# A change to a kernel

A Trainium2 kernel in Tile. Each change is traced through the code before it is run; then its result is given, and at the end why.

## The inputs

From the reference program:

~~~python
D_MODEL = 1024
BATCH = 1
SEQ = 2048
DEPTH = 1
MIX_WIDTH = D_MODEL
HEAD_DIM = 64
ATTN_WIDTH = MIX_WIDTH // 2
N_Q_HEADS = ATTN_WIDTH // HEAD_DIM
N_KV_HEADS = 2
KV_WIDTH = N_KV_HEADS * HEAD_DIM
TOK_WIDTH = MIX_WIDTH - ATTN_WIDTH
N_TOK_HEADS = TOK_WIDTH // HEAD_DIM
N_IN = ATTN_WIDTH + 2 * KV_WIDTH + 2 * TOK_WIDTH
CHUNK = 128
Q_BLOCK = 128
GRID_W = 64
ROPE_THETA = 10000.0
D_FF = 2816
CONV_W = 3
N_MOD = 6
EPS = 1e-6
kernel_name = "hybrid_attn_gmlp_convffn_encoder_layer"
_drawn_inputs = setup_inputs
def setup_inputs(seed: int = 0) -> dict:
    key = jax.random.key(seed)
    ks = jax.random.split(key, 24)
    f32 = jnp.float32
    L, D = DEPTH, D_MODEL
    def nrm(k, shape, scale):
        return jax.random.normal(k, shape, f32) * scale
    def gain(k, shape):
        return 1.0 + 0.05 * jax.random.normal(k, shape, f32)
    return {
        "x": nrm(ks[0], (BATCH, SEQ, D), 1.0),
        "c": nrm(ks[1], (BATCH, D), 1.0),
        "w_ada": nrm(ks[2], (L, D, N_MOD * D), 0.5 * D ** -0.5),
        "b_ada": nrm(ks[3], (L, N_MOD * D), 0.01),
        "g_norm1": gain(ks[4], (L, D)),
        "w_in": nrm(ks[5], (L, D, N_IN), D ** -0.5),
        "g_q": gain(ks[6], (L, HEAD_DIM)),
        "g_k": gain(ks[7], (L, HEAD_DIM)),
        "g_tok_v": gain(ks[8], (L, HEAD_DIM)),
        "w_s": nrm(ks[9], (L, N_TOK_HEADS, CHUNK, CHUNK), CHUNK ** -0.5),
        "b_s": 1.0 + nrm(ks[10], (L, N_TOK_HEADS, CHUNK), 0.01),
        "g_attn_out": gain(ks[11], (L, ATTN_WIDTH)),
        "g_tok_out": gain(ks[12], (L, TOK_WIDTH)),
        "w_out": nrm(ks[13], (L, MIX_WIDTH, D), MIX_WIDTH ** -0.5),
        "g_norm2": gain(ks[14], (L, D)),
        "w_up": nrm(ks[15], (L, D, 2 * D_FF), D ** -0.5),
        "w_conv": nrm(ks[16], (L, CONV_W, 2 * D_FF), CONV_W ** -0.5),
        "b_conv": nrm(ks[17], (L, 2 * D_FF), 0.01),
        "w_down": nrm(ks[18], (L, D_FF, D), D_FF ** -0.5),
        "g_final": gain(ks[19], (D,)),
    }
def setup_inputs(seed=0):
    import zlib
    import numpy as np
    out = dict(_drawn_inputs(seed))
    spreads = {}
    factors = {'b_ada': 3.893,
     'g_norm1': 4.34,
     'g_q': 8.0,
     'g_k': 8.0,
     'g_tok_v': 8.0,
     'b_s': 8.0,
     'g_attn_out': 5.425,
     'g_tok_out': 5.475,
     'g_norm2': 4.156,
     'b_conv': 8.0}
    for name, (base, spread) in spreads.items():
        noise = np.random.default_rng([zlib.crc32(name.encode()), seed]).standard_normal(out[name].shape)
        drawn = base * np.exp(spread * noise) if base else spread * noise
        out[name] = __import__('jax').numpy.asarray(drawn.astype(out[name].dtype))
    for name, factor in factors.items():
        out[name] = (out[name] * factor).astype(out[name].dtype)
    return out
~~~

## The kernel

This version passes the check below. Parts that the changes do not touch are left out, as marked.

~~~python
from contextlib import ExitStack
import concourse.bass as bass
import concourse.tile as tile
from concourse import mybir
from concourse.masks import make_identity
from concourse._compat import with_exitstack
F32 = mybir.dt.float32
F32R = mybir.dt.float32r
AF = mybir.ActivationFunctionType
ALU = mybir.AluOpType
AX = mybir.AxisListType
PSUM = bass.MemoryType.PSUM
DRAM = bass.MemoryType.DRAM
P = 128
S = 2048
D = 1024
NT = S // P
KT = D // P
NH = 8
NKV = 2
HD = 64
QB = 512
NB = S // QB
TPB = QB // P
HB = 256
NSB = S // HB
TPH = HB // P
QKV = 768
# ... lines 29 to 34 stand in the diff
SCALE = HD ** -0.5
V_C, V_BADA, V_G1, V_G2, V_GMIX, V_WCONV, V_BCONV, V_BS = 0, 8, 56, 64, 72, 80, 212, 256
NV = 264
R_GF, R_BG1, R_BG2, R_GQK, R_GV = 0, 1024, 2048, 3072, 3712
NR = 4224
@with_exitstack
def tile_encoder_layer(
    ctx: ExitStack,
    tc: tile.TileContext,
# ... lines 44 to 52 left out
    rope: bass.AP,
    out: bass.AP,
):
    nc = tc.nc
    const = ctx.enter_context(tc.tile_pool(name="const", bufs=1))
    dram = ctx.enter_context(tc.tile_pool(name="dram", bufs=1, space=DRAM))
    ident = const.tile([P, P], F32, name="ident")
    make_identity(nc, ident)
    ones = const.tile([P, P], F32, name="ones")
# ... lines 62 to 67 stand in the diff
    ql_d = [dram.tile([P, 4, QB], F32, name=f"ql_d{b}") for b in range(NB)]
    kh_d = dram.tile([P, S], F32, name="kh_d")
    kl_d = dram.tile([P, S], F32, name="kl_d")
    v_d = dram.tile([P, NT, NKV, 2 * HD], F32, name="v_d")
    gu_d = dram.tile([P, NT, 512], F32, name="gu_d")
    gv_d = dram.tile([P, NT, 512], F32, name="gv_d")
    tok_d = dram.tile([P, NT, 512], F32, name="tok_d")
    x2_d = dram.tile([P, NT, D], F32, name="x2_d")
    xn_d = [dram.tile([P, KT, HALF], F32, name=f"xn_d{h}") for h in range(NHALF)]
    g_d = dram.tile([NJ, P, S], F32, name="g_d")
    def rms_factor(pool, ss, n, width, name, bufs=None):
        r = pool.tile([P, n], F32, name=name, bufs=bufs)
        nc.gpsimd.tensor_scalar(out=r, in0=ss, scalar1=1.0 / width, scalar2=EPS, op0=ALU.mult, op1=ALU.add)
        nc.gpsimd.tensor_tensor(out=r, in0=r, in1=mhalf[:, 0:n], op=ALU.pow)
        return r
    def matmul3(ps, ah, al, bh, bl, first, last):
        nc.tensor.matmul(ps, lhsT=ah, rhs=bh, start=first, stop=False)
        nc.tensor.matmul(ps, lhsT=ah, rhs=bl, start=False, stop=False)
        nc.tensor.matmul(ps, lhsT=al, rhs=bh, start=False, stop=last)
    silu_c = const.tile([P, KT], F32, name="silu_c")
    nc.scalar.activation(out=silu_c, in_=vec[:, V_C:V_C + KT], func=AF.Silu)
    gate1_d = dram.tile([P, D], F32, name="gate1_d")
    gate2_d = dram.tile([P, D], F32, name="gate2_d")
    def ada_columns(lo, n, accs, wa_tile):
        w_ = n // len(accs)
        for kt in range(KT):
            w = wa_tile()
            nc.sync.dma_start(out=w[:, 0:n], in_=w_ada[kt * P:(kt + 1) * P, lo:lo + n])
            for c, acc in enumerate(accs):
                wc = w[:, c * w_:(c + 1) * w_]
                if kt == 0:
                    nc.vector.tensor_scalar(out=acc, in0=wc, scalar1=silu_c[:, 0:1], scalar2=None, op0=ALU.mult)
                else:
                    nc.vector.scalar_tensor_tensor(
                        out=acc, in0=wc, scalar=silu_c[:, kt:kt + 1], in1=acc, op0=ALU.mult, op1=ALU.add)
            yield
    def ada_to_partitions(ps, accs, lo, name):
        m, per = KT, KT // len(accs)
        for j in range(m):
            acc = accs[j // per]
            nc.tensor.matmul(ps[:, j:j + 1], lhsT=acc[:, (j % per) * P:(j % per + 1) * P], rhs=ones[:, 0:1],
                             start=True, stop=True)
        o = const.tile([P, m], F32, name=name)
        nc.vector.tensor_tensor(out=o, in0=ps[:, 0:m], in1=vec[:, V_BADA + lo // P:V_BADA + lo // P + m], op=ALU.add)
        return o
    def gains(mod_sc, g_at, name):
        o = const.tile([P, KT], F32, name=name)
        nc.vector.scalar_tensor_tensor(
            out=o, in0=mod_sc, scalar=1.0, in1=vec[:, g_at:g_at + KT], op0=ALU.add, op1=ALU.mult)
# ... lines 117 to 122 stand in the diff
    pps = p1.enter_context(tc.tile_pool(name="pps1", bufs=2, space=PSUM))
    def load_x(sb):
        xs = []
        for i in range(TPH):
            t = sb * TPH + i
            xt = wk.tile([P, D], F32, name="xt", tag="xt", bufs=4)
            nc.sync.dma_start(out=xt, in_=x[t * P:(t + 1) * P, :])
            xs.append(xt)
        return xs
    def wa_tile():
        return wk.tile([P, D], F32, name="wa", tag="xt", bufs=4)
    accs = [wk.tile([P, 512], F32, name=f"acc_c{c}", tag="qkA") for c in range(2)]
    for _ in ada_columns(D, D, accs, wa_tile):
# ... lines 136 to 139 left out
    for _ in ada_columns(0, D, accs, wa_tile):
        pass
    b1 = ada_to_partitions(pps.tile([P, 512], F32, name="ps_s1", tag="tp"), accs, 0, "b1")
    xs = load_x(0)
    wAh, wAl, wBh, wBl = [], [], [], []
    def split_weights(pool, kt, lo, n, tag, hs, ls):
        raw = wk.tile([P, D], F32, name=f"raw{tag}{kt}", tag="xt", bufs=4)
# ... lines 147 to 149 left out
        nc.scalar.copy(out=h, in_=raw[:, 0:n])
# ... lines 151 to 153 left out
    for kt in range(KT):
# ... lines 155 to 159 left out
    def norm_x(xs):
        ss = wk.tile([P, TPH], F32, name="ssx")
        for i in range(TPH):
            junk = wk.tile([P, D], mybir.dt.bfloat16, name="junk", tag="h32")
            nc.scalar.activation(out=junk, in_=xs[i], func=AF.Square, accum_out=ss[:, i:i + 1])
        r = rms_factor(wk, ss, TPH, D, "rx")
        for i in range(TPH):
            nc.vector.tensor_scalar(out=xs[i], in0=xs[i], scalar1=r[:, i:i + 1], scalar2=None, op0=ALU.mult)
    def h_pair(sb, xs, kp):
        tp = pps.tile([P, 2, HB], F32, name="tpx", tag="tp")
        h32 = wk.tile([P, 2, HB], F32, name="h32", tag="h32")
        for k in range(2):
            kt = 2 * kp + k
            for i in range(TPH):
                nc.tensor.transpose(out=tp[:, k, i * P:(i + 1) * P], in_=xs[i][:, kt * P:(kt + 1) * P], identity=ident)
            nc.scalar.activation(out=h32[:, k, :], in_=tp[:, k, :], func=AF.Identity, scale=s1[:, kt:kt + 1],
                                 bias=b1[:, kt:kt + 1])
        h = wk.tile([P, 2, HB], F32R, name=f"Hh{sb}_{kp}", tag="Hh", bufs=8)
        l = wk.tile([P, 2, HB], F32R, name=f"Hl{sb}_{kp}", tag="Hl", bufs=8)
        nc.scalar.copy(out=h, in_=h32)
        nc.vector.tensor_tensor(out=l, in0=h32, in1=h.bitcast(F32), op=ALU.subtract)
        return h, l
    def project(ps, H, i, wh, wl, lo, hi):
        tok = slice(i * P, (i + 1) * P)
        for kt in range(KT):
            h, l = H[kt // 2]
            matmul3(ps[:, lo:hi], h[:, kt % 2, tok], l[:, kt % 2, tok], wh[kt][:, lo:hi], wl[kt][:, lo:hi],
                    kt == 0, kt == KT - 1)
# ... lines 188 to 201 left out
        nc.scalar.copy(out=vt[:, :, HD:2 * HD], in_=vps)
# ... lines 203 to 218 left out
    def qk_transposes(t, qk):
        b, c = t // TPB, slice((t % TPB) * P, (t % TPB + 1) * P)
        tp = pps.tile([P, 512], F32, name="tpq", tag="tp")
# ... lines 222 to 226 left out
        nc.scalar.copy(out=qh, in_=tv)
# ... lines 228 to 230 left out
        tk = pps.tile([P, 512], F32, name="tpk", tag="tp")
# ... lines 232 to 234 left out
        nc.scalar.copy(out=kh, in_=tk[:, 0:P])
# ... lines 236 to 238 left out
    def z_post(t, ps):
        v = wk.tile([P, 512], F32, name="v")
        nc.scalar.activation(out=v, in_=ps[:, 512:1024], func=AF.Gelu_apprx_tanh)
        u = wk.tile([P, 512], F32, name="u")
        nc.scalar.activation(out=u, in_=ps[:, 0:512], func=AF.Gelu_apprx_tanh)
        nc.sync.dma_start(out=gu_d[:, t], in_=u)
        sq = wk.tile([P, 512], F32, name="sqv", tag="qkA")
        nc.scalar.activation(out=sq, in_=v, func=AF.Square)
        s8 = wk.tile([P, NH], F32, name="s8")
        nc.vector.tensor_reduce(out=s8, in_=sq.rearrange("p (h d) -> p h d", d=HD), axis=AX.X, op=ALU.add)
        r8 = rms_factor(wk, s8, NH, HD, "r8")
        v3 = v.rearrange("p (h d) -> p h d", d=HD)
# ... lines 251 to 308 stand in the diff
        nc.sync.dma_start(out=K1[i][HD:P, :].bitcast(F32), in_=kl_d[hd, :])
        nc.sync.dma_start(out=K2[i][0:HD, :].bitcast(F32), in_=kh_d[hd, :])
        nc.vector.tensor_scalar(
            out=K2[i][HD:HD + 1, :].rearrange("p (a q) -> p a q", q=P),
            in0=ones[HD:HD + 1, :].unsqueeze(1).broadcast_to([1, NT, P]),
            scalar1=-1.0, scalar2=None, op0=ALU.mult)
# ... lines 315 to 321 stand in the diff
            nc.sync.dma_start(out=ws_raw, in_=w_sT)
            wsh = ep.tile([P, NH, P], F32R, name="wsh", bufs=1)
            wsl = ep.tile([P, NH, P], F32R, name="wsl", bufs=1)
            nc.scalar.copy(out=wsh, in_=ws_raw)
            nc.vector.tensor_tensor(out=wsl, in0=ws_raw, in1=wsh.bitcast(F32), op=ALU.subtract)
            yield
            for sb in range(NSB):
                ts = slice(sb * TPH, (sb + 1) * TPH)
# ... lines 330 to 338 left out
                for q in range(2):
                    tp = ps_m.tile([P, 4, TPH, HD], F32, name="tpe", tag="m")
# ... lines 341 to 344 left out
                    for k in range(4):
                        hd = 4 * q + k
                        hs = slice(hd * HD, (hd + 1) * HD)
                        nc.vector.scalar_tensor_tensor(
                            out=u[:, :, hs], in0=tp[:, k], scalar=vec[:, V_BS + hd:V_BS + hd + 1], in1=u[:, :, hs],
                            op0=ALU.add, op1=ALU.mult)
                    yield
                ss = ep.tile([P, TPH], F32, name="sst")
                for i in range(TPH):
                    junk = ep.tile([P, 512], mybir.dt.bfloat16, name="junkt", bufs=1)
# ... lines 355 to 387 stand in the diff
        wo = p2.enter_context(tc.tile_pool(name="wo", bufs=1))
        mods["gate1"] = wo.tile([P, D], F32, name="gate1")
        nc.sync.dma_start(out=mods["gate1"], in_=gate1_d)
        for kt in range(KT):
            raw = wk.tile([P, D], F32, name=f"rawo{kt}", tag="x2")
# ... lines 393 to 484 stand in the diff
            nc.tensor.transpose(out=tp[:, c * P:(c + 1) * P], in_=src[:, c * P:(c + 1) * P], identity=ident)
        h = wk.tile([P, 512], F32R, name="mh", bufs=2)
        l = wk.tile([P, 512], F32R, name="ml", bufs=2)
# ... lines 488 to 551 stand in the diff
            if prev is not None:
                next(prev, None)
            max_piece(n + 1, kt)
            due += steps / (7.0 * NT)
            while due >= 1.0:
                next(filler, None)
                due -= 1.0
        max_finish(n + 1)
        prev = cur
        if hq == NH - 1:
            for _ in filler:
# ... lines 563 to 601 stand in the diff
                y = wk.tile([P, HALF + 2], F32, name=f"y{ab}")
                cy = carry[:, ch, :]
                nc.scalar.activation(out=y[:, 1:HALF + 1], in_=z, func=AF.Identity, scale=w[1],
                                     bias=vec[:, V_BCONV + ch:V_BCONV + ch + 1])
                nc.vector.scalar_tensor_tensor(out=y[:, 2:HALF + 1], in0=z[:, 0:HALF - 1], scalar=w[0],
                                               in1=y[:, 2:HALF + 1], op0=ALU.mult, op1=ALU.add)
                if hf:
                    nc.gpsimd.tensor_tensor(out=y[:, 1:2], in0=y[:, 1:2], in1=cy[:, 1:2], op=ALU.add)
# ... lines 610 to 612 left out
                else:
                    nc.vector.scalar_tensor_tensor(out=y[:, 1:HALF], in0=z[:, 1:HALF], scalar=w[2],
                                                   in1=y[:, 1:HALF], op0=ALU.mult, op1=ALU.add)
                    nc.scalar.mul(cy[:, 1:2], z[:, HALF - 1:HALF], w[0])
                    nc.gpsimd.tensor_scalar(out=cy[:, 0:1], in0=y[:, HALF:HALF + 1], scalar1=1.0, scalar2=None,
                                            op0=ALU.mult)
                ys.append(y)
            lo, hi = (0, HALF + 1) if hf else (1, HALF)
            g = wk.tile([P, HALF + 2], F32, name="g")
            nc.scalar.activation(out=g[:, lo:hi], in_=ys[0][:, lo:hi], func=AF.Silu)
            nc.vector.tensor_tensor(out=g[:, lo:hi], in0=g[:, lo:hi], in1=ys[1][:, lo:hi], op=ALU.mult)
            t0 = hf * HALF - 1 + lo
            nc.sync.dma_start(out=g_d[j, :, t0:t0 + hi - lo], in_=g[:, lo:hi])
    p3.close()
    p4 = ExitStack()
    wk = p4.enter_context(tc.tile_pool(name="wk4", bufs=2))
    ps_y = p4.enter_context(tc.tile_pool(name="ps_y", bufs=1, space=PSUM))
    gate2 = wk.tile([P, D], F32, name="gate2", bufs=1)
    nc.sync.dma_start(out=gate2, in_=gate2_d)
    g_f = wk.tile([P, D], F32, name="g_f", bufs=1)
# ... lines 633 to 657 stand in the diff
            o = wk.tile([P, D], F32, name="o", bufs=3)
            for c in range(2):
                cs = slice(c * 512, (c + 1) * 512)
                nc.vector.tensor_tensor(out=o[:, cs], in0=ys[i][c], in1=gate2[:, cs], op=ALU.mult)
            nc.vector.tensor_tensor(out=o, in0=o, in1=x2, op=ALU.add)
            so = wk.tile([P, 1], F32, name="so")
            nc.scalar.activation(out=x2, in_=o, func=AF.Square, accum_out=so)
            ro = rms_factor(wk, so, 1, D, "ro")
# ... lines 666 to 668 left out
def _layout(inputs):
# ... lines 670 to 679 left out
    ], axis=1)
    b_ada = a["b_ada"][0]
    rows = np.concatenate([
# ... lines 683 to 688 left out
    ac = (pos % 64).astype(f32)[:, None] * inv[None, :]
    cos = np.concatenate([np.cos(ar), np.cos(ar), np.cos(ac), np.cos(ac)], axis=1)
    sin = np.concatenate([-np.sin(ar), np.sin(ar), -np.sin(ac), np.sin(ac)], axis=1)
    rope = np.stack([cos, sin]).astype(f32).reshape(2, NT, P, HD).transpose(2, 0, 1, 3)
# ... lines 693 to 699 left out
def _build(arrays):
    import concourse.bacc as bacc
    nc = bacc.Bacc("TRN2", target_bir_lowering=False, num_devices=1)
    args = [nc.dram_tensor(k, v.shape, mybir.dt.from_np(v.dtype), kind="ExternalInput").ap() for k, v in arrays.items()]
    args.append(nc.dram_tensor("out_0_dram", (S, D), F32, kind="ExternalOutput").ap())
# ... lines 705 to 713 left out
~~~

## The check

Each version is built for the chip and then run in the instruction-level simulator with its race detector on. The run must end, and the outputs must be finite and agree with the reference within bounds. A version can fail by a data race, a semaphore race, a deadlock, NaN or inf, wrong values, a read of memory that it has not written, or a refusal by the build. The simulator fills memory that was never written with NaN and refuses most reads of bytes that still belong to an earlier tile. Tile gives a tile its slot at its first write; tiles of one tag take their slots in the order in which the code first writes them, while other ready work may be reordered; a deadlock over slots is found when the kernel is built.

## Change 1, to the kernel above

~~~diff
--- before.py
+++ after.py
@@ -29,6 +29,7 @@
 NZ = 1024
 FF = 2816
 NJ = FF // P
+JT = 5
 HALF = 1024
 NHALF = S // HALF
 EPS = 1e-6
@@ -62,6 +63,12 @@
     nc.vector.memset(ones, 1.0)
     mhalf = const.tile([P, 16], F32, name="mhalf")
     nc.vector.memset(mhalf, -0.5)
+    fold = const.tile([P, HD], F32, name="fold")
+    nc.gpsimd.tensor_copy(out=fold[0:HD, :], in_=ident[0:HD, 0:HD])
+    nc.gpsimd.tensor_copy(out=fold[HD:P, :], in_=ident[HD:P, HD:P])
+    sum_cols = const.tile([P, HD + 2], F32R, name="sum_cols")
+    nc.vector.tensor_scalar(out=sum_cols[:, 0:HD], in0=ones[:, 0:HD], scalar1=0.0, scalar2=None, op0=ALU.mult)
+    nc.vector.tensor_copy(out=sum_cols[:, HD:HD + 2], in_=ones[:, 0:2])
     vec = const.tile([P, NV], F32, name="vec")
     nc.sync.dma_start(out=vec, in_=vecs)
     qh_d = [dram.tile([P, 4, QB], F32, name=f"qh_d{b}") for b in range(NB)]
@@ -117,6 +124,7 @@
         return o
     pr = ExitStack()
     wA = pr.enter_context(tc.tile_pool(name="wA", bufs=1, side="right"))
+    ps_m = ctx.enter_context(tc.tile_pool(name="ps_m", bufs=2, space=PSUM, side="right"))
     p1 = ExitStack()
     wB = p1.enter_context(tc.tile_pool(name="wB", bufs=1))
     wk = p1.enter_context(tc.tile_pool(name="wk1", bufs=2))
@@ -251,58 +259,86 @@
         nc.vector.tensor_tensor(out=v3, in0=v3, in1=r8.unsqueeze(2).broadcast_to([P, NH, HD]), op=ALU.mult)
         nc.gpsimd.tensor_tensor(out=v, in0=v, in1=g_v, op=ALU.mult)
         nc.sync.dma_start(out=gv_d[:, t], in_=v)
+    mods = {k: const.tile([P, KT], F32, name=f"mod_{k}") for k in ("b2", "c2")}
+    def ada_background():
+        for dst, lo, r_at in (("gate1", 2 * D, R_BG1), ("b2", 3 * D, None), ("c2", 4 * D, None)):
+            for half in range(2):
+                cl = lo + half * 512
+                acc = wk.tile([P, 512], F32, name="bacc", bufs=1)
+                def wa():
+                    return wk.tile([P, 512], F32, name="bwa", bufs=1)
+                yield from ada_columns(cl, 512, [acc], wa)
+                ps = pps.tile([P, 512], F32, name="psb", tag="tp")
+                if r_at is not None:
+                    g = wa()
+                    nc.sync.dma_start(out=g, in_=rows[r_at + half * 512:r_at + (half + 1) * 512].partition_broadcast(P))
+                    nc.tensor.matmul(ps, lhsT=ones, rhs=acc, start=True, stop=True)
+                    nc.vector.tensor_tensor(out=g, in0=ps, in1=g, op=ALU.add)
+                    nc.sync.dma_start(out=gate1_d[:, half * 512:(half + 1) * 512], in_=g)
+                else:
+                    for j in range(4):
+                        nc.tensor.matmul(ps[:, j:j + 1], lhsT=acc[:, j * P:(j + 1) * P], rhs=ones[:, 0:1],
+                                         start=True, stop=True)
+                    at = V_BADA + cl // P
+                    nc.vector.tensor_tensor(out=mods[dst][:, half * 4:half * 4 + 4], in0=ps[:, 0:4],
+                                            in1=vec[:, at:at + 4], op=ALU.add)
+                yield
+        mods["s2"] = gains(mods["c2"], V_G2, "s2")
+    background = ada_background()
+    ready = []
+    ropes = {}
+    def qkv_tile(t, H):
+        sb, i = divmod(t, TPH)
+        if i == 0:
+            ropes[sb] = wk.tile([P, 2, TPH, HD], F32, name="rope_sb")
+            nc.sync.dma_start(out=ropes[sb], in_=rope[:, :, sb * TPH:(sb + 1) * TPH, :])
+        ps = pps.tile([P, 1024], F32, name="psA", tag="big")
+        project(ps, H, i, wAh, wAl, 0, 512)
+        project(ps, H, i, wAh, wAl, 512, QKV)
+        if ready:
+            qk_transposes(*ready.pop())
+        ready.append((t, qkv_post(t, ps, ropes[sb])))
+        next(background, None)
+        next(background, None)
+    def z_tile(t, H):
+        ps = pps.tile([P, 1024], F32, name="psB", tag="big")
+        project(ps, H, t % TPH, wBh, wBl, 512, 1024)
+        if ready:
+            qk_transposes(*ready.pop())
+        project(ps, H, t % TPH, wBh, wBl, 0, 512)
+        z_post(t, ps)
+        next(background, None)
+        next(background, None)
     norm_x(xs)
     H = [h_pair(0, xs, kp) for kp in range(KT // 2)]
     xs = load_x(1)
     for kt in range(KT):
         split_weights(wB, kt, QKV, NZ, "wB", wBh, wBl)
-    ready = []
-    for sb in range(NSB):
-        rope_sb = wk.tile([P, 2, TPH, HD], F32, name="rope_sb")
-        nc.sync.dma_start(out=rope_sb, in_=rope[:, :, sb * TPH:(sb + 1) * TPH, :])
-        more = sb + 1 < NSB
+    for sb in range(NSB - 2):
         Hn = []
+        norm_x(xs)
         for i in range(TPH):
-            t = sb * TPH + i
-            if i == 0 and more:
-                norm_x(xs)
-            ps = pps.tile([P, 1024], F32, name="psA", tag="big")
-            project(ps, H, i, wAh, wAl, 0, 512)
-            project(ps, H, i, wAh, wAl, 512, QKV)
-            if more:
-                Hn.append(h_pair(sb + 1, xs, i))
-            ready.append((t, qkv_post(t, ps, rope_sb)))
-        if not more:
-            pr.close()
+            qkv_tile(sb * TPH + i, H)
+            Hn.append(h_pair(sb + 1, xs, i))
         for i in range(TPH):
-            t = sb * TPH + i
-            ps = pps.tile([P, 1024], F32, name="psB", tag="big")
-            project(ps, H, i, wBh, wBl, 512, 1024)
-            qk_transposes(*ready.pop(0))
-            project(ps, H, i, wBh, wBl, 0, 512)
-            if more:
-                Hn.append(h_pair(sb + 1, xs, 2 + i))
-            z_post(t, ps)
-        if sb + 2 < NSB:
-            xs = load_x(sb + 2)
+            z_tile(sb * TPH + i, H)
+            Hn.append(h_pair(sb + 1, xs, 2 + i))
+        xs = load_x(sb + 2)
         H = Hn
-    p1.close()
-    p2 = ExitStack()
-    kv = p2.enter_context(tc.tile_pool(name="kv", bufs=1, side="right"))
-    wk = p2.enter_context(tc.tile_pool(name="wk2", bufs=2))
-    ps_s = p2.enter_context(tc.tile_pool(name="ps_s", bufs=4, space=PSUM))
-    ps_o = p2.enter_context(tc.tile_pool(name="ps_o", bufs=1, space=PSUM))
-    ps_m = p2.enter_context(tc.tile_pool(name="ps_m", bufs=2, space=PSUM))
-    fold = const.tile([P, HD], F32, name="fold")
-    nc.gpsimd.tensor_copy(out=fold[0:HD, :], in_=ident[0:HD, 0:HD])
-    nc.gpsimd.tensor_copy(out=fold[HD:P, :], in_=ident[HD:P, HD:P])
+    Hn = []
+    norm_x(xs)
+    for i in range(TPH):
+        qkv_tile((NSB - 2) * TPH + i, H)
+        Hn += [h_pair(NSB - 1, xs, 2 * i + k) for k in range(2)]
+    for i in range(TPH):
+        qkv_tile((NSB - 1) * TPH + i, Hn)
+    pr.close()
+    pk = ExitStack()
+    kv = pk.enter_context(tc.tile_pool(name="kv", bufs=1, side="right"))
     VW = 2 * HD + 2
     K1 = [kv.tile([P, S], F32R, name=f"K1_{i}") for i in range(NKV)]
     K2 = [kv.tile([HD + 1, S], F32R, name=f"K2_{i}") for i in range(NKV)]
-    V = [(kv, wk)[i].tile([P, NT, VW], F32R, name=f"V{i}", bufs=1) for i in range(NKV)]
-    maxcol = [wk.tile([P, TPB, HD + 1], F32, name=f"maxcol{i}", bufs=1) for i in range(2)]
-    for i in range(2):
-        nc.gpsimd.memset(maxcol[i], 0.0)
+    V = [kv.tile([P, NT, VW], F32R, name="V0"), None]
     def load_kv(i):
         hd = slice(i * HD, (i + 1) * HD)
         nc.sync.dma_start(out=K1[i][0:HD, :].bitcast(F32), in_=kh_d[hd, :])
@@ -315,7 +351,121 @@
         nc.sync.dma_start(out=V[i][:, :, 0:2 * HD].bitcast(F32), in_=v_d[:, :, i, :])
         nc.vector.tensor_copy(out=V[i][:, :, 2 * HD:VW],
                               in_=ones[:, 0:2 * NT].rearrange("p (t c) -> p t c", c=2))
-    mods = {}
+    units = [(b, hq) for b in range(NB) for hq in range(NH)]
+    NU = len(units)
+    X1, X2, mx, attn = {}, {}, {}, {}
+    def load_q(n):
+        if n >= NU:
+            return
+        b, hq = units[n]
+        rows_ = slice((hq % 2) * HD, (hq % 2 + 1) * HD)
+        pool = kv if n % 3 < 2 else at
+        X1[n] = pool.tile([P, QB], F32R, name=f"X1_{n}", tag=f"X1_{n % 3}", bufs=1)
+        X2[n] = pool.tile([HD + 1, QB], F32R, name=f"X2_{n}", tag=f"X2_{n % 3}", bufs=1)
+        nc.sync.dma_start(out=X1[n][0:HD, :].bitcast(F32), in_=qh_d[b][rows_, hq // 2, :])
+        nc.sync.dma_start(out=X1[n][HD:P, :].bitcast(F32), in_=qh_d[b][rows_, hq // 2, :])
+        nc.sync.dma_start(out=X2[n][0:HD, :].bitcast(F32), in_=ql_d[b][rows_, hq // 2, :])
+    def max_piece(n, p, pool=None, tag="s"):
+        if n >= NU:
+            return
+        i = units[n][1] // 4
+        a, c = divmod(p, 4)
+        if p == 0:
+            mx[n] = kv.tile([P, TPB, 4], F32, name="mx", bufs=2)
+        s = (pool or ps_s).tile([P, 512], F32, name="sp", tag=tag)
+        nc.tensor.matmul(s, lhsT=X1[n][:, a * P:(a + 1) * P], rhs=K1[i][:, c * 512:(c + 1) * 512], start=True, stop=True)
+        nc.vector.tensor_reduce(out=mx[n][:, a, c:c + 1], in_=s, axis=AX.X, op=ALU.max)
+    load_kv(0)
+    load_q(0)
+    load_q(1)
+    for k in range(4):
+        z_tile((NSB - 2) * TPH + k, (H, Hn)[k // TPH])
+        if k >= 2:
+            for p in range(8 * (k - 2), 8 * (k - 1)):
+                max_piece(0, p, ps_m, "m")
+    for _ in background:
+        pass
+    p1.close()
+    pat = ExitStack()
+    at = pat.enter_context(tc.tile_pool(name="at", bufs=2, side="right"))
+    p2 = ExitStack()
+    wk = p2.enter_context(tc.tile_pool(name="wk2", bufs=2))
+    ps_s = pat.enter_context(tc.tile_pool(name="ps_s", bufs=4, space=PSUM))
+    ps_o = pat.enter_context(tc.tile_pool(name="ps_o", bufs=1, space=PSUM))
+    V[1] = at.tile([P, NT, VW], F32R, name="V1", bufs=1)
+    maxcol = [at.tile([P, TPB, HD + 1], F32, name=f"maxcol{i}", bufs=1) for i in range(2)]
+    for i in range(2):
+        nc.gpsimd.memset(maxcol[i], 0.0)
+    def max_finish(n):
+        if n >= NU:
+            return
+        mc = maxcol[n % 2]
+        nc.vector.tensor_reduce(out=mc[:, :, HD], in_=mx[n], axis=AX.X, op=ALU.max)
+        tp = ps_m.tile([P, 512], F32, name="tpm1", tag="m")
+        for a in range(TPB):
+            nc.tensor.transpose(out=tp[0:HD + 1, a * P:(a + 1) * P], in_=mc[:, a, :], identity=ident)
+        nc.scalar.copy(out=X2[n][HD:HD + 1, :], in_=tp[HD:HD + 1, :])
+    def attend(n):
+        b, hq = units[n]
+        i = hq // 4
+        if hq == 0:
+            attn[b] = [wk.tile([P, 512], F32, name=f"attn{b}_{a}", tag="attn", bufs=6) for a in range(TPB)]
+        pool_pl = (1, 5, 9, 13) if b == 0 else (3, 11)
+        sum_pe = tuple(range(0, NT, 2)) if b == 0 else ()
+        sum_pool = [kt for kt in range(NT) if kt not in sum_pe]
+        o1 = ps_o.tile([P, 512], F32, name="o1")
+        o2 = ps_o.tile([P, 512], F32, name="o2")
+        acc = at.tile([P, 512], F32, name="acc")
+        pend = []
+        def values(kt, ph, pl):
+            first = kt == 0
+            nc.tensor.matmul(o1, lhsT=V[i][:, kt, 0:2 * HD], rhs=ph, start=first, stop=kt == NT - 1)
+            if kt in sum_pe:
+                nc.tensor.matmul(o2[0:HD + 2, :], lhsT=sum_cols, rhs=ph, start=first, stop=False)
+                first = False
+            nc.tensor.matmul(o2[0:HD + 2, :], lhsT=V[i][:, kt, HD:VW], rhs=pl, start=first, stop=kt == NT - 1)
+        for kt in range(NT):
+            kc = slice(kt * P, (kt + 1) * P)
+            s = ps_s.tile([P, 512], F32, name="st", tag="s")
+            nc.tensor.matmul(s, lhsT=K1[i][:, kc], rhs=X1[n], start=True, stop=False)
+            nc.tensor.matmul(s, lhsT=K2[i][:, kc], rhs=X2[n], start=False, stop=True)
+            ph = at.tile([P, 512], F32R, name="ph", bufs=4)
+            pl = at.tile([P, 512], F32R, name="pl", bufs=3)
+            if kt in pool_pl:
+                p = at.tile([P, 512], F32, name="p32", bufs=1)
+                nc.scalar.activation(out=p, in_=s, func=AF.Exp, scale=SCALE)
+                nc.scalar.copy(out=ph, in_=p)
+                nc.gpsimd.tensor_tensor(out=pl, in0=p, in1=ph.bitcast(F32), op=ALU.subtract)
+            else:
+                nc.scalar.activation(out=s, in_=s, func=AF.Exp, scale=SCALE)
+                nc.scalar.copy(out=ph, in_=s)
+                nc.vector.tensor_tensor(out=pl, in0=s, in1=ph.bitcast(F32), op=ALU.subtract)
+            if kt == sum_pool[0]:
+                nc.gpsimd.tensor_scalar(out=acc, in0=ph.bitcast(F32), scalar1=1.0, scalar2=None, op0=ALU.mult)
+            elif kt in sum_pool:
+                nc.gpsimd.tensor_tensor(out=acc, in0=acc, in1=ph.bitcast(F32), op=ALU.add)
+            pend.append((kt, ph, pl))
+            if len(pend) > 2:
+                values(*pend.pop(0))
+            yield
+        for v in pend:
+            values(*v)
+        os_ = at.tile([P, 512], F32, name="os")
+        nc.scalar.copy(out=os_, in_=o1)
+        nc.vector.tensor_tensor(out=os_[0:HD, :], in0=o2[0:HD, :], in1=os_[0:HD, :], op=ALU.add)
+        nc.vector.tensor_tensor(out=acc[HD:HD + 1, :], in0=o2[HD:HD + 1, :], in1=acc[HD:HD + 1, :], op=ALU.add)
+        yield
+        yield
+        of = ps_m.tile([P, TPB, P], F32, name="of", tag="m")
+        for a in range(TPB):
+            ac = slice(a * P, (a + 1) * P)
+            nc.tensor.matmul(of[:, a, 0:HD], lhsT=os_[:, ac], rhs=fold, start=True, stop=True)
+            nc.tensor.matmul(of[:, a, HD:HD + 1], lhsT=acc[:, ac], rhs=ones[:, 0:1], start=True, stop=True)
+        ri = at.tile([P, TPB], F32, name="ri")
+        nc.vector.reciprocal(out=ri, in_=of[:, :, HD])
+        for a in range(TPB):
+            nc.vector.tensor_scalar(out=attn[b][a][:, hq * HD:(hq + 1) * HD], in0=of[:, a, 0:HD],
+                                    scalar1=ri[:, a:a + 1], scalar2=None, op0=ALU.mult)
     def early():
         with tc.tile_pool(name="early", bufs=2) as ep:
             ws_raw = ep.tile([P, NH, P], F32, name="ws_raw", tag="wa", bufs=3)
@@ -355,33 +505,9 @@
                     nc.scalar.activation(out=junk, in_=u[:, i, :], func=AF.Square, accum_out=ss[:, i:i + 1])
                 r = rms_factor(ep, ss, TPH, 512, "rt")
                 for i in range(TPH):
-                    nc.vector.tensor_scalar(out=u[:, i, :], in0=u[:, i, :], scalar1=r[:, i:i + 1], scalar2=None,
-                                            op0=ALU.mult)
+                    nc.scalar.mul(u[:, i, :], u[:, i, :], r[:, i:i + 1])
                 nc.sync.dma_start(out=tok_d[:, ts], in_=u)
                 yield
-            def wa():
-                return ep.tile([P, D], F32, name="wa", tag="wa", bufs=3)
-            def gate(lo, r_at):
-                acc = ep.tile([P, D], F32, name="acc", tag="acc", bufs=1)
-                yield from ada_columns(lo, D, [acc], wa)
-                g = ep.tile([P, D], F32, name="gate", tag="gate", bufs=1)
-                nc.sync.dma_start(out=g, in_=rows[r_at:r_at + D].partition_broadcast(P))
-                for c in range(2):
-                    cs = slice(c * 512, (c + 1) * 512)
-                    ps = ps_m.tile([P, 512], F32, name="psg", tag="m")
-                    nc.tensor.matmul(ps, lhsT=ones, rhs=acc[:, cs], start=True, stop=True)
-                    nc.vector.tensor_tensor(out=g[:, cs], in0=ps, in1=g[:, cs], op=ALU.add)
-                mods[lo] = g
-            yield from gate(2 * D, R_BG1)
-            nc.sync.dma_start(out=gate1_d, in_=mods[2 * D])
-            for key, lo in (("b2", 3 * D), ("c2", 4 * D)):
-                acc = ep.tile([P, D], F32, name="acc", tag="acc", bufs=1)
-                yield from ada_columns(lo, D, [acc], wa)
-                mods[key] = ada_to_partitions(ps_m.tile([P, 512], F32, name="psb", tag="m"), [acc], lo, key)
-            mods["s2"] = gains(mods["c2"], V_G2, "s2")
-            yield from gate(5 * D, R_BG2)
-            nc.sync.dma_start(out=gate2_d, in_=mods[5 * D])
-            yield
         yield from load_wout()
     wOh, wOl = [], []
     def load_wout():
@@ -393,92 +519,12 @@
             nc.sync.dma_start(out=raw, in_=w_out[kt * P:(kt + 1) * P, :])
             h = wo.tile([P, D], F32R, name=f"wOh{kt}")
             l = wo.tile([P, D], F32R, name=f"wOl{kt}")
-            nc.vector.tensor_scalar(out=raw, in0=raw, scalar1=vec[:, V_GMIX + kt:V_GMIX + kt + 1], scalar2=None,
-                                    op0=ALU.mult)
+            nc.scalar.mul(raw, raw, vec[:, V_GMIX + kt:V_GMIX + kt + 1])
             nc.scalar.copy(out=h, in_=raw)
             nc.vector.tensor_tensor(out=l, in0=raw, in1=h.bitcast(F32), op=ALU.subtract)
             wOh.append(h)
             wOl.append(l)
             yield
-    units = [(b, hq) for b in range(NB) for hq in range(NH)]
-    NU = len(units)
-    X1, X2, mx, attn = {}, {}, {}, {}
-    def load_q(n):
-        if n >= NU:
-            return
-        b, hq = units[n]
-        if hq == 0:
-            attn[b] = wk.tile([P, TPB, 512], F32, name="attn")
-        rows_ = slice((hq % 2) * HD, (hq % 2 + 1) * HD)
-        X1[n] = wk.tile([P, QB], F32R, name="X1", bufs=3)
-        X2[n] = wk.tile([HD + 1, QB], F32R, name="X2", bufs=3)
-        nc.sync.dma_start(out=X1[n][0:HD, :].bitcast(F32), in_=qh_d[b][rows_, hq // 2, :])
-        nc.sync.dma_start(out=X1[n][HD:P, :].bitcast(F32), in_=qh_d[b][rows_, hq // 2, :])
-        nc.sync.dma_start(out=X2[n][0:HD, :].bitcast(F32), in_=ql_d[b][rows_, hq // 2, :])
-    def max_piece(n, p):
-        if n >= NU:
-            return
-        i = units[n][1] // 4
-        a, c = divmod(p, 4)
-        if p == 0:
-            mx[n] = wk.tile([P, TPB, 4], F32, name="mx")
-        s = ps_s.tile([P, 512], F32, name="sp", tag="s")
-        nc.tensor.matmul(s, lhsT=X1[n][:, a * P:(a + 1) * P], rhs=K1[i][:, c * 512:(c + 1) * 512], start=True, stop=True)
-        nc.vector.tensor_reduce(out=mx[n][:, a, c:c + 1], in_=s, axis=AX.X, op=ALU.max)
-    def max_finish(n):
-        if n >= NU:
-            return
-        mc = maxcol[n % 2]
-        nc.vector.tensor_reduce(out=mc[:, :, HD], in_=mx[n], axis=AX.X, op=ALU.max)
-        tp = ps_m.tile([P, 512], F32, name="tpm1", tag="m")
-        for a in range(TPB):
-            nc.tensor.transpose(out=tp[0:HD + 1, a * P:(a + 1) * P], in_=mc[:, a, :], identity=ident)
-        nc.scalar.copy(out=X2[n][HD:HD + 1, :], in_=tp[HD:HD + 1, :])
-    def attend(n):
-        b, hq = units[n]
-        i = hq // 4
-        o1 = ps_o.tile([P, 512], F32, name="o1")
-        o2 = ps_o.tile([P, 512], F32, name="o2")
-        acc = wk.tile([P, 512], F32, name="acc")
-        pend = []
-        def values(kt, ph, pl):
-            nc.tensor.matmul(o1, lhsT=V[i][:, kt, 0:2 * HD], rhs=ph, start=kt == 0, stop=kt == NT - 1)
-            nc.tensor.matmul(o2[0:HD + 2, :], lhsT=V[i][:, kt, HD:VW], rhs=pl, start=kt == 0, stop=kt == NT - 1)
-        for kt in range(NT):
-            kc = slice(kt * P, (kt + 1) * P)
-            s = ps_s.tile([P, 512], F32, name="st", tag="s")
-            nc.tensor.matmul(s, lhsT=K1[i][:, kc], rhs=X1[n], start=True, stop=False)
-            nc.tensor.matmul(s, lhsT=K2[i][:, kc], rhs=X2[n], start=False, stop=True)
-            nc.scalar.activation(out=s, in_=s, func=AF.Exp, scale=SCALE)
-            ph = wk.tile([P, 512], F32R, name="ph", bufs=4)
-            pl = wk.tile([P, 512], F32R, name="pl", bufs=3)
-            nc.scalar.copy(out=ph, in_=s)
-            nc.vector.tensor_tensor(out=pl, in0=s, in1=ph.bitcast(F32), op=ALU.subtract)
-            if kt == 0:
-                nc.gpsimd.tensor_scalar(out=acc, in0=ph.bitcast(F32), scalar1=1.0, scalar2=None, op0=ALU.mult)
-            else:
-                nc.gpsimd.tensor_tensor(out=acc, in0=acc, in1=ph.bitcast(F32), op=ALU.add)
-            pend.append((kt, ph, pl))
-            if len(pend) > 2:
-                values(*pend.pop(0))
-            yield
-        for v in pend:
-            values(*v)
-        os_ = wk.tile([P, 512], F32, name="os")
-        nc.scalar.copy(out=os_, in_=o1)
-        nc.vector.tensor_tensor(out=os_[0:HD, :], in0=o2[0:HD, :], in1=os_[0:HD, :], op=ALU.add)
-        nc.vector.tensor_tensor(out=acc[HD:HD + 1, :], in0=o2[HD:HD + 1, :], in1=acc[HD:HD + 1, :], op=ALU.add)
-        yield
-        yield
-        of = ps_m.tile([P, TPB, P], F32, name="of", tag="m")
-        for a in range(TPB):
-            ac = slice(a * P, (a + 1) * P)
-            nc.tensor.matmul(of[:, a, 0:HD], lhsT=os_[:, ac], rhs=fold, start=True, stop=True)
-            nc.tensor.matmul(of[:, a, HD:HD + 1], lhsT=acc[:, ac], rhs=ones[:, 0:1], start=True, stop=True)
-        ri = wk.tile([P, TPB], F32, name="ri")
-        nc.vector.reciprocal(out=ri, in_=of[:, :, HD])
-        nc.vector.tensor_tensor(out=attn[b][:, :, hq * HD:(hq + 1) * HD], in0=of[:, :, 0:HD],
-                                in1=ri.unsqueeze(2).broadcast_to([P, TPB, HD]), op=ALU.mult)
     def mixed_T(src):
         tp = ps_m.tile([P, 512], F32, name="tpm2", tag="m")
         for c in range(4):
@@ -488,64 +534,73 @@
         nc.scalar.copy(out=h, in_=tp)
         nc.vector.tensor_tensor(out=l, in0=tp, in1=h.bitcast(F32), op=ALU.subtract)
         return h, l
-    def out_proj(b):
-        for i in range(TPB):
-            t = b * TPB + i
-            at = attn[b][:, i, :]
-            tk = wk.tile([P, 512], F32, name="tk")
-            nc.sync.dma_start(out=tk, in_=tok_d[:, t])
+    def out_proj(b, acc_pool, acc_tag):
+        t0 = b * TPB
+        def prep(i):
+            tk = wk.tile([P, 512], F32, name="tk", bufs=1)
+            nc.sync.dma_start(out=tk, in_=tok_d[:, t0 + i])
+            a_ = attn[b][i]
+            sa = wk.tile([P, 1], F32, name="sa")
+            junk = wk.tile([P, D], mybir.dt.bfloat16, name="junk2", bufs=1)
+            nc.scalar.activation(out=junk[:, 0:512], in_=a_, func=AF.Square, accum_out=sa)
+            ra = rms_factor(wk, sa, 1, 512, "ra")
+            nc.vector.tensor_scalar(out=a_, in0=a_, scalar1=ra, scalar2=None, op0=ALU.mult)
+            m0 = mixed_T(tk)
+            yield
+            m1 = mixed_T(a_)
+            yield
+            return m0, m1
+        def half(mt, x2, c):
+            cs = slice(c * 512, (c + 1) * 512)
+            po = acc_pool.tile([P, 512], F32, name="po", tag=acc_tag)
+            for n, kt in enumerate([4, 5, 6, 7, 0, 1, 2, 3]):
+                h, l = mt[0] if kt >= 4 else mt[1]
+                ks = slice((kt % 4) * P, (kt % 4 + 1) * P)
+                matmul3(po, h[:, ks], l[:, ks], wOh[kt][:, cs], wOl[kt][:, cs], n == 0, n == KT - 1)
+                yield
+            nc.vector.tensor_tensor(out=x2[:, cs], in0=po, in1=mods["gate1"][:, cs], op=ALU.mult)
+        def residual(t, x2):
             xt = wk.tile([P, D], F32, name="x3", bufs=1)
             nc.sync.dma_start(out=xt, in_=x[t * P:(t + 1) * P, :])
-            sa = wk.tile([P, 1], F32, name="sa")
-            junk = wk.tile([P, D], mybir.dt.bfloat16, name="junk2", bufs=1)
-            nc.scalar.activation(out=junk[:, 0:512], in_=at, func=AF.Square, accum_out=sa)
-            ra = rms_factor(wk, sa, 1, 512, "ra")
-            nc.vector.tensor_scalar(out=at, in0=at, scalar1=ra, scalar2=None, op0=ALU.mult)
-            mt = [mixed_T(tk)]
-            yield
-            mt.append(mixed_T(at))
-            yield
-            x2 = wk.tile([P, D], F32, name="x2")
-            for c in range(2):
-                cs = slice(c * 512, (c + 1) * 512)
-                po = ps_m.tile([P, 512], F32, name="po", tag="m")
-                for n, kt in enumerate([4, 5, 6, 7, 0, 1, 2, 3]):
-                    h, l = mt[0] if kt >= 4 else mt[1]
-                    ks = slice((kt % 4) * P, (kt % 4 + 1) * P)
-                    matmul3(po, h[:, ks], l[:, ks], wOh[kt][:, cs], wOl[kt][:, cs], n == 0, n == KT - 1)
-                    yield
-                nc.vector.tensor_tensor(out=x2[:, cs], in0=po, in1=mods["gate1"][:, cs], op=ALU.mult)
             nc.gpsimd.tensor_tensor(out=x2, in0=x2, in1=xt, op=ALU.add)
             nc.sync.dma_start(out=x2_d[:, t], in_=x2)
             sx = wk.tile([P, 1], F32, name="sx")
+            junk = wk.tile([P, D], mybir.dt.bfloat16, name="junk2", bufs=1)
             nc.scalar.activation(out=junk, in_=x2, func=AF.Square, accum_out=sx)
             rx = rms_factor(wk, sx, 1, D, "rx2")
             nc.vector.tensor_scalar(out=x2, in0=x2, scalar1=rx, scalar2=None, op0=ALU.mult)
-            yield
+        def post(t, x2):
+            hf, tt = divmod(t, HALF // P)
             for c in range(2):
                 tp = ps_m.tile([P, 512], F32, name="tpx2", tag="m")
                 for k in range(4):
                     kt = 4 * c + k
                     nc.tensor.transpose(out=tp[:, k * P:(k + 1) * P], in_=x2[:, kt * P:(kt + 1) * P], identity=ident)
-                xe = wk.tile([P, 4, P], F32, name="xe")
+                xe = wk.tile([P, 4, P], F32, name="xe", bufs=1)
                 nc.scalar.copy(out=xe.rearrange("p k q -> p (k q)"), in_=tp)
-                hf, tt = divmod(t, HALF // P)
                 nc.sync.dma_start(out=xn_d[hf][:, 4 * c:4 * c + 4, tt * P:(tt + 1) * P], in_=xe)
                 yield
-    load_kv(0)
-    load_q(0)
-    load_q(1)
-    for p in range(16):
-        max_piece(0, p)
+        mt = yield from prep(0)
+        last = None
+        for i in range(TPB):
+            x2 = wk.tile([P, D], F32, name="x2")
+            yield from half(mt, x2, 0)
+            if last:
+                yield from post(*last)
+            nxt = (yield from prep(i + 1)) if i + 1 < TPB else None
+            yield from half(mt, x2, 1)
+            residual(t0 + i, x2)
+            last, mt = (t0 + i, x2), nxt
+        yield from post(*last)
     max_finish(0)
     load_kv(1)
-    steps = 4 * 21
+    steps = 4 * 20
     filler, due = early(), 0.0
     prev = None
     for n, (b, hq) in enumerate(units):
         load_q(n + 2)
         if b > 0 and hq == 1:
-            filler, due = out_proj(b - 1), 0.0
+            filler, due = out_proj(b - 1, ps_m, "m"), 0.0
         cur = attend(n)
         for kt in range(NT):
             next(cur, None)
@@ -563,39 +618,62 @@
                 pass
     for _ in prev:
         pass
-    for _ in out_proj(NB - 1):
+    pat.close()
+    pk.close()
+    p3 = ExitStack()
+    w3 = p3.enter_context(tc.tile_pool(name="w3", bufs=2, side="right"))
+    h3a = p3.enter_context(tc.tile_pool(name="h3a", bufs=4, side="right"))
+    ps_z = p3.enter_context(tc.tile_pool(name="ps_z", bufs=2, space=PSUM))
+    ptail = ExitStack()
+    ps_x = ptail.enter_context(tc.tile_pool(name="ps_x", bufs=2, space=PSUM))
+    for _ in out_proj(NB - 1, ps_x, "x"):
         pass
+    ptail.close()
     p2.close()
-    p3 = ExitStack()
     wk = p3.enter_context(tc.tile_pool(name="wk3", bufs=2))
-    ps_z = p3.enter_context(tc.tile_pool(name="ps_z", bufs=2, space=PSUM))
     carry = const.tile([P, 2 * NJ, 2], F32, name="carry")
+    def ada_gate2():
+        for half in range(2):
+            acc = wk.tile([P, 512], F32, name="acc3", bufs=1)
+            def wa():
+                return wk.tile([P, 512], F32, name="wa3")
+            yield from ada_columns(5 * D + half * 512, 512, [acc], wa)
+            g = wa()
+            nc.sync.dma_start(out=g, in_=rows[R_BG2 + half * 512:R_BG2 + (half + 1) * 512].partition_broadcast(P))
+            ps = ps_m.tile([P, 512], F32, name="psg", tag="m")
+            nc.tensor.matmul(ps, lhsT=ones, rhs=acc, start=True, stop=True)
+            nc.vector.tensor_tensor(out=g, in0=ps, in1=g, op=ALU.add)
+            nc.sync.dma_start(out=gate2_d[:, half * 512:(half + 1) * 512], in_=g)
+            yield
+    background = ada_gate2()
+    orders = (tuple(range(KT)), (4, 5, 6, 7, 0, 1, 2, 3))
     for hf in range(NHALF):
-        Hh, Hl = [], []
-        for kt in range(KT):
-            raw = wk.tile([P, HALF], F32, name="hraw")
+        Hh, Hl = [None] * KT, [None] * KT
+        for kt in orders[hf]:
+            raw = h3a.tile([P, HALF], F32, name="hraw", bufs=2)
             nc.sync.dma_start(out=raw, in_=xn_d[hf][:, kt, :])
-            nc.scalar.activation(out=raw, in_=raw, func=AF.Identity, scale=mods["s2"][:, kt:kt + 1], bias=mods["b2"][:, kt:kt + 1])
-            h = wk.tile([P, HALF], F32R, name="H3h", bufs=KT + 1)
-            l = wk.tile([P, HALF], F32R, name="H3l", bufs=KT + 1)
-            nc.vector.tensor_copy(out=h, in_=raw)
-            nc.gpsimd.tensor_tensor(out=l, in0=raw, in1=h.bitcast(F32), op=ALU.subtract)
-            Hh.append(h)
-            Hl.append(l)
+            nc.scalar.activation(out=raw, in_=raw, func=AF.Identity, scale=mods["s2"][:, kt:kt + 1],
+                                 bias=mods["b2"][:, kt:kt + 1])
+            pool, part, nb = (h3a, "a", 4) if kt < 4 else (wk, "b", 8)
+            Hh[kt] = pool.tile([P, HALF], F32R, name=f"H3h{hf}_{kt}", tag="H3h" + part, bufs=nb)
+            Hl[kt] = pool.tile([P, HALF], F32R, name=f"H3l{hf}_{kt}", tag="H3l" + part, bufs=nb)
+            nc.vector.tensor_copy(out=Hh[kt], in_=raw)
+            nc.vector.tensor_tensor(out=Hl[kt], in0=raw, in1=Hh[kt].bitcast(F32), op=ALU.subtract)
         for j in range(NJ):
-            raw = wk.tile([P, KT, 2, P], F32, name="wuraw")
+            raw = w3.tile([P, KT, 2, P], F32, name="wuraw")
             nc.sync.dma_start(out=raw, in_=w_up[j])
-            wh = wk.tile([P, KT, 2, P], F32R, name="wuh")
-            wl = wk.tile([P, KT, 2, P], F32R, name="wul")
+            wh = w3.tile([P, KT, 2, P], F32R, name="wuh")
+            wl = w3.tile([P, KT, 2, P], F32R, name="wul")
             nc.scalar.copy(out=wh, in_=raw)
             nc.gpsimd.tensor_tensor(out=wl, in0=raw, in1=wh.bitcast(F32), op=ALU.subtract)
+            next(background, None)
             ys = []
             for ab in range(2):
                 ch = ab * NJ + j
                 w = [vec[:, V_WCONV + tap * 2 * NJ + ch:V_WCONV + tap * 2 * NJ + ch + 1] for tap in range(3)]
-                z = ps_z.tile([P, HALF], F32, name=f"z{ab}")
-                for kt in range(KT):
-                    for a, bb, first, last in ((wh, Hh, kt == 0, False), (wh, Hl, False, False), (wl, Hh, False, kt == KT - 1)):
+                z = ps_z.tile([P, HALF], F32, name="z")
+                for n, kt in enumerate(orders[hf]):
+                    for a, bb, first, last in ((wh, Hh, n == 0, False), (wh, Hl, False, False), (wl, Hh, False, n == KT - 1)):
                         for c in range(HALF // 512):
                             nc.tensor.matmul(z[:, c * 512:(c + 1) * 512], lhsT=a[:, kt, ab, :],
                                              rhs=bb[kt][:, c * 512:(c + 1) * 512], start=first, stop=last)
@@ -633,25 +711,33 @@
     nc.sync.dma_start(out=g_f, in_=rows[R_GF:R_GF + D].partition_broadcast(P))
     for b in range(NB):
         ys = [[ps_y.tile([P, 512], F32, name=f"y{i}_{c}") for c in range(2)] for i in range(TPB)]
+        ops = []
+        def products(i, j):
+            gh, gl, wh, wl = ops[j]
+            ts = slice(i * P, (i + 1) * P)
+            for a, w, first, last in ((gh, wh, j == 0, False), (gh, wl, False, False), (gl, wh, False, j == NJ - 1)):
+                for c in range(2):
+                    nc.tensor.matmul(ys[i][c], lhsT=a[:, ts], rhs=w[:, c * 512:(c + 1) * 512], start=first, stop=last)
         for j in range(NJ):
             graw = wk.tile([P, QB], F32, name="graw", bufs=4)
             nc.sync.dma_start(out=graw, in_=g_d[j, :, b * QB:(b + 1) * QB])
-            gh = wk.tile([P, QB], F32R, name="gh", bufs=4)
-            gl = wk.tile([P, QB], F32R, name="gl", bufs=4)
+            gh = wk.tile([P, QB], F32R, name="gh", bufs=8)
+            gl = wk.tile([P, QB], F32R, name="gl", bufs=8)
             nc.vector.tensor_copy(out=gh, in_=graw)
             nc.vector.tensor_tensor(out=gl, in0=graw, in1=gh.bitcast(F32), op=ALU.subtract)
             wraw = wk.tile([P, D], F32, name="wdraw", bufs=4)
             nc.sync.dma_start(out=wraw, in_=w_down[j * P:(j + 1) * P, :])
-            wh = wk.tile([P, D], F32R, name="wdh", bufs=4)
-            wl = wk.tile([P, D], F32R, name="wdl", bufs=4)
+            wh = wk.tile([P, D], F32R, name="wdh", bufs=8)
+            wl = wk.tile([P, D], F32R, name="wdl", bufs=8)
             nc.scalar.copy(out=wh, in_=wraw)
             nc.gpsimd.tensor_tensor(out=wl, in0=wraw, in1=wh.bitcast(F32), op=ALU.subtract)
-            for i in range(TPB):
-                ts = slice(i * P, (i + 1) * P)
-                for a, w, first, last in ((gh, wh, j == 0, False), (gh, wl, False, False), (gl, wh, False, j == NJ - 1)):
-                    for c in range(2):
-                        nc.tensor.matmul(ys[i][c], lhsT=a[:, ts], rhs=w[:, c * 512:(c + 1) * 512], start=first, stop=last)
+            ops.append((gh, gl, wh, wl))
+            if j < NJ - JT:
+                for i in range(TPB):
+                    products(i, j)
         for i in range(TPB):
+            for j in range(NJ - JT, NJ):
+                products(i, j)
             t = b * TPB + i
             x2 = wk.tile([P, D], F32, name="x2f", bufs=4)
             nc.sync.dma_start(out=x2, in_=x2_d[:, t])
~~~

### Trace

1. The diff in order.
 - `JT = 5` is a count for the last phase.
 - `fold` moves up; new `sum_cols` [128, 66] F32R in `const`.
 - `ps_m` (2 PSUM buffers, `side="right"`) leaves `p2` and is entered on `ctx`.
 - `ada_background` computes gate1, b2, c2 during phase 1, using `bacc`, `bwa` and PSUM tag `tp`.
 - `qkv_tile` and `z_tile` replace the phase 1 loop body; the last two super-blocks are reordered, with q, k, v first, then `pr.close()`, `kv`, `load_kv(0)`, `load_q`, and the four last z tiles.
 - `load_q`, `max_piece`, `max_finish` and `attend` move; X1/X2 get three tags in `kv` and `at`; row sums for b = 0 are split between PE and GpSimd.
 - `early` loses its gate code; some multiplies go to ScalarE.
 - `out_proj` is pipelined with `prep`, `half`, `residual`, `post`.
 - Phase 3: pools `w3`, `h3a`, `ps_z`, `ps_x`; `ada_gate2`; order of kt for the second half; one `z` tag.
 - Phase 4: operand buffers 4 to 8, and the last 5 j products delayed per i.

2. `sum_cols` and `fold`. `sum_cols[:, 0:HD]` is ones times 0.0, and `[:, HD:HD + 2]` is ones, so all 66 columns are written before use. `ident` and `ones` are written before them. Both are SBUF operands, legal on GpSimd and VectorE.

3. Row sums in `attend`. For b = 0, `sum_pe` is 0, 2, ..., 14 and `sum_pool` 1, 3, ..., 15. At kt 0 the `sum_cols` matmul has start=True and then `first = False`, so the pl product accumulates onto it. Does row 64 of o2 then hold the even ph sums and all pl sums? Columns 64 and 65 of `sum_cols` are ones and its first 64 are zeros, so rows 0 to 63 keep only the pl·V values. `acc` is started at kt == 1 by `sum_pool[0]`; for b > 0, `sum_pool[0]` is 0. Row 64 is added into `acc[HD:HD + 1]`, and the `ones` matmul sums the partitions. The value is right, and the single `first_mm` per bank follows the Trainium skill's PSUM rule for an accumulation group.

4. PSUM banks in phase 1. `pps` has bufs=2: tag `big` is [128, 1024] F32, 4 KiB, two banks, times 2 gives 4; tag `tp` is 2 KiB, times 2 gives 2. With `ps_m` at 2, the total is 8 of 8. `psb` shares `tp`. It fits exactly.

5. Phase 2: `ps_s` 4, `ps_o` o1 and o2 at 1 each, `ps_m` 2: 8. The `max_piece(0, p, ps_m, "m")` calls use tag `m`, since `ps_s` does not exist yet. Every `ps_m` tile is one bank. Fits.

6. Phase 3: `pat.close()` releases `ps_s` and `ps_o`. `ps_z` holds `z`, [128, 1024], two banks times 2 = 4; `ps_x` 2; `ps_m` 2: 8. After `ptail.close()` it is 6. `ada_gate2` uses `ps_m` through `psg`. Fits.

7. Phase 4. The lines are `p3.close()`, `p4 = ExitStack()`, `ps_y = p4.enter_context(tc.tile_pool(name="ps_y", bufs=1, space=PSUM))`, and `ys = [[ps_y.tile([P, 512], F32, name=f"y{i}_{c}") for c in range(2)] for i in range(TPB)]`. TPB = 4, so eight tiles, each 512 × 4 = 2048 bytes, one bank. All eight must be live together: for j < 17 every i from 0 to 3 accumulates into both of its tiles in turn. That is 8 banks.
 Which other PSUM pools are open there? `pps` closed with `p1`, `ps_s` and `ps_o` with `pat`, `ps_x` with `ptail`, `ps_z` with `p3`. For `ps_m`, the only line is `ps_m = ctx.enter_context(...)`; `ctx` is the function's own stack, closed on return. Between `p3.close()` and `ps_y` the printed lines contain no close for it. Before the change it sat in `p2` and was gone by `p2.close()`.
 The demand is thus 8 + 2 = 10 banks. The Trainium skill gives PSUM as 8 banks of 2 KiB per partition, 16 KiB; the need is 20 KiB. No room remains for `ps_y`, whatever side `ps_m` grows from.

8. Order of the k transposes. In the steady loop, `qkv_tile(0)` appends, `qkv_tile(1)` pops 0 and appends 1, `z_tile(0)` pops 1: `ready` ends empty. In the tail, tiles 12 to 15 go through `qkv_tile`; 13 pops 12, 14 pops 13, 15 pops 14, leaving 15 in `ready`. Then `load_kv(0)` is written, reading `kh_d[hd, :]` and `kl_d[hd, :]` over all 2048 columns. Only after it does `z_tile(12)` run `qk_transposes(*ready.pop())` for tile 15.
 Is there anything that writes columns 1920 to 2047 earlier? `kh` is produced inside `qk_transposes` by `nc.scalar.copy(out=kh, in_=tk[:, 0:P])`; the store to `kh_d` is in left-out lines, but its source does not exist before that call. Program order gives the load before the write, so Tile would order the write after the read. K1 and K2 of head group 0 would hold DRAM bytes never written. This is a second fault, at run time, met only if the build ends. `load_kv(1)` comes later and is unaffected.

9. Names. `at` inside `ada_background` is a local integer; `load_q` takes the outer pool `at`, needed first for n = 2, after its creation. `load_q(0)` and `(1)` use `kv`. `wk` in `ada_background` is still `wk1`, as the generator is drained before `p1.close()`. `mods["s2"]` is set on that drain.

10. `out_proj`: `prep` returns its pair by `yield from`; `half` consumes `mt` before it is replaced. `mh`/`ml` have bufs=2 with two pairs in use: `prep(i + 1)` comes between `half(mt, x2, 0)` and `half(mt, x2, 1)`, so four pairs would be wanted. Does this deadlock? `h` is first written for pair three while pair one is still read by the later `half`. The new pair's slot waits for the release of the pair of tile i, whose last readers are the matmuls of `half(..., 1)`, written after. The PE transposes for the new pair do not need `mh`, only `tp`; two `tp` slots of tag `m` are filled with the two new transposes, and their release needs the waiting `h` copies. In the filler case `po` also comes from tag `m`, behind those tiles in first-write order. `po` then waits for a slot held by `tp`, which waits for an `mh` slot, freed only by matmuls into that `po`. Pair three is `prep(1)` itself, with two slots held by `prep(0)`: the cycle is real if the bufs=2 line stands unchanged, and it is printed as context. A slot cycle is thus a further build-time fault.

11. Weighing. Three faults: ten banks asked of eight, a slot cycle in `out_proj`, and an early read of `kh_d`. The first two both concern the build; the third needs a run. Space for pools is fixed by plain sums that no schedule changes, while the cycle shows in scheduling of slots. The forecast is a refusal for lack of PSUM when `ps_y` is placed beside `ps_m`, with a deadlock as the main alternative.

Verdict before the run: the build refuses it (chance of passing: 3 in 100).

### Result

The version was refused by the build.

~~~text
ValueError: Not enough space for pool "ps_y" with 16 kb per partition, max_allocated=0 in MemoryType.PSUM. There was 6 banks left
  Pool allocated at kernel.py:707
  line 797, in kernel: nc = _build(arrays)
  line 792, in _build: tile_encoder_layer(tc, *args)
~~~

## Trying a fix

Step 7 found it: the message's pool "ps_y" and its 16 kb are the eight `ys` banks, and "6 banks left" is eight less `ps_m`'s two. `ps_m` needs its own stack, closed after `p3`. Steps 8 and 10 name two further faults; both are mended as well.

~~~diff
--- before.py
+++ after.py
@@ -125,5 +125,6 @@
     pr = ExitStack()
     wA = pr.enter_context(tc.tile_pool(name="wA", bufs=1, side="right"))
-    ps_m = ctx.enter_context(tc.tile_pool(name="ps_m", bufs=2, space=PSUM, side="right"))
+    pmid = ExitStack()
+    ps_m = pmid.enter_context(tc.tile_pool(name="ps_m", bufs=2, space=PSUM, side="right"))
     p1 = ExitStack()
     wB = p1.enter_context(tc.tile_pool(name="wB", bufs=1))
@@ -333,4 +334,5 @@
     for i in range(TPH):
         qkv_tile((NSB - 1) * TPH + i, Hn)
+    qk_transposes(*ready.pop())
     pr.close()
     pk = ExitStack()
@@ -530,6 +532,6 @@
         for c in range(4):
             nc.tensor.transpose(out=tp[:, c * P:(c + 1) * P], in_=src[:, c * P:(c + 1) * P], identity=ident)
-        h = wk.tile([P, 512], F32R, name="mh", bufs=2)
-        l = wk.tile([P, 512], F32R, name="ml", bufs=2)
+        h = wk.tile([P, 512], F32R, name="mh", bufs=3)
+        l = wk.tile([P, 512], F32R, name="ml", bufs=3)
         nc.scalar.copy(out=h, in_=tp)
         nc.vector.tensor_tensor(out=l, in0=tp, in1=h.bitcast(F32), op=ALU.subtract)
@@ -703,4 +705,5 @@
             nc.sync.dma_start(out=g_d[j, :, t0:t0 + hi - lo], in_=g[:, lo:hi])
     p3.close()
+    pmid.close()
     p4 = ExitStack()
     wk = p4.enter_context(tc.tile_pool(name="wk4", bufs=2))
~~~

With `ps_m` closed, `ps_y` finds all 8 banks. Tile 15's transposes now precede `load_kv(0)`. A third `mh`/`ml` slot lets one `tp` bank go, so `po` can run and free the oldest operand. The extra slots take 4 KiB of SBUF per partition, by the printed tiles likely within the space left. A remaining slot cycle through `of`, `attn` and tag `m`, or a fault in left-out lines, is the main risk. Chance of passing: 77 in 100.

The patched version passed the check.

The run confirms that `ps_y` finds its banks once `pmid.close()` follows `p3.close()`; that cures the fault. The patched version was not run on a chip. The hunks for `qk_transposes` and for `mh` and `ml` were not tested alone, so the faults of steps 8 and 10 stay unproven. Nothing of the change is given up, but three slots make the fourth operand wait where four would not.

## Why change 1 failed

The rule is the code's bank arithmetic with a capacity from the Trainium skill's page on PSUM: 8 banks of 2 KiB per partition, shared by every pool still open. The `ys` tiles have bufs=1 and must all be live at once, so they leave room for no other PSUM pool. Before the change `ps_m` sat in `p2` and was closed by `p2.close()`, long before phase 4.

On a chip. The build refuses this version, so no program exists and nothing reaches a chip.

The trace in hindsight. Step 7 decided it, and the message bears out its sum. Step 9 has a false sentence: it says that `mods["s2"]` is set on the drain. `ada_background` yields 9 times for each of 6 halves, 54 in all, and the 55th `next` comes inside `qkv_tile` for tile 15 (48 calls in the steady loop, then two per tail tile). So `gains` runs there, and the later drain finds the generator finished. This does not touch the verdict.

Steps 8 and 10 named two more faults, which the first run could not show, because the build stopped at `ps_y`. The patched version has neither: tile 15's transposes come before `load_kv(0)`, and "mh" and "ml" have bufs=3. Step 10 counts four operands as wanted; three are enough to pass, because the third lets one bank of tag "m" go to `po`, whose matmuls then free the oldest operand. No run settles either doubt; both stay likely. Step 8 leaned on left-out lines for the store to `kh_d`, and said so.

To carry over. When a PSUM pool is moved to a longer-lived stack, add its banks to every later phase up to the point where that stack closes, and compare each total with 8.
